# A change to a kernel

A Trainium2 kernel in raw Bass. Each change is traced through the code before it is run; then its result is given, and at the end why.

## The inputs

From the reference program:

~~~python
D_MODEL = 1024
BATCH = 1
SEQ = 256
DEPTH = 4
N_MIXERS = 3
N_MLA_LAYERS = (DEPTH + 2) // 3
N_SWA_LAYERS = (DEPTH + 1) // 3
N_FOX_LAYERS = DEPTH // 3
BLOCK = 128
NEG_INF = -1e30
RMS_EPS = 1e-6
LN_EPS = 1e-5
DEEPNORM_ALPHA = (2 * DEPTH) ** 0.25
DEEPNORM_BETA = (8 * DEPTH) ** -0.25
MLA_HEADS = 16
MLA_NOPE_DIM = 64
MLA_ROPE_DIM = 32
MLA_V_DIM = 64
MLA_Q_RANK = 384
MLA_KV_RANK = 256
ROPE_THETA = 10000.0
MLA_WIDTH = MLA_HEADS * MLA_V_DIM
MLA_IN = MLA_Q_RANK + MLA_KV_RANK + MLA_ROPE_DIM + MLA_WIDTH
SWA_Q_HEADS = 16
SWA_KV_HEADS = 4
SWA_GROUP = SWA_Q_HEADS // SWA_KV_HEADS
SWA_HEAD_DIM = 64
WINDOW = 128
SWA_WIDTH = SWA_Q_HEADS * SWA_HEAD_DIM
SWA_KV_WIDTH = SWA_KV_HEADS * SWA_HEAD_DIM
SWA_IN = 2 * SWA_WIDTH + 2 * SWA_KV_WIDTH
FOX_HEADS = 16
FOX_HEAD_DIM = 64
FOX_WIDTH = FOX_HEADS * FOX_HEAD_DIM
FOX_IN = 4 * FOX_WIDTH + FOX_HEADS
DEPTH_2 = 1
POOL_WINDOWS = (2, 4, 8, 16)
POOL_GROUPS = len(POOL_WINDOWS)
POOL_WIDTH = D_MODEL // 2
EPS = 1e-6
def setup_inputs(seed=0):
    out = dict(first_inputs(seed))
    for name, value in second_inputs(seed + 1).items():
        if name != "x":
            out[name + "_2"] = value
    return out
def setup_inputs(seed=0):
    import zlib
    import numpy as np
    out = dict(_drawn_inputs(seed))
    spreads = {}
    factors = {'mla_q_norm': 8.0,
     'mla_kv_norm': 8.0,
     'swa_sinks': 8.0,
     'b_ada_2': 4.449,
     'norm_mix_g_2': 8.0,
     'pool_scale_2': 3.227,
     'norm_ffn_g_2': 23.878,
     'norm_final_g_2': 7.813}
    for name, (base, spread) in spreads.items():
        noise = np.random.default_rng([zlib.crc32(name.encode()), seed]).standard_normal(out[name].shape)
        drawn = base * np.exp(spread * noise) if base else spread * noise
        out[name] = jnp.asarray(drawn.astype(out[name].dtype))
    for name, factor in factors.items():
        out[name] = (out[name] * factor).astype(out[name].dtype)
    return out
~~~

## The kernel

This version passes the check below. Parts that the changes do not touch are left out, as marked.

~~~python
import concourse.bass as bass
import numpy as np
from concourse import mybir
from contextlib import ExitStack
F32 = mybir.dt.float32
F32R = mybir.dt.float32r
U32 = mybir.dt.uint32
ALU = mybir.AluOpType
ACT = mybir.ActivationFunctionType
AX = mybir.AxisListType
P = 128
S = 256
B = S // P
D = 1024
KD = D // P
DEPTH = 4
# ... lines 17 to 20 left out
HEADS = 16
HD = 64
Q_RANK, KV_RANK, ROPE = 384, 256, 32
MLA_DK = HD + ROPE
MLA_IN = Q_RANK + KV_RANK + ROPE + D
LATENT = Q_RANK + KV_RANK
MLA_GATE = LATENT + ROPE
SWA_KV = 4
SWA_GROUP = HEADS // SWA_KV
# ... lines 30 to 38 left out
TOPK = 16
HK = PEER_HEADS * TOPK
COLS = 512
CK = 4
CHUNK = CK * COLS
PIECE = CHUNK // 2
PACE = 15
PK = CK // 2
# ... lines 47 to 52 stand in the diff
REST = X_TOK + B * D
KEPT = [("ident", P), ("iota", NKEYS), ("zeros", P)]
TABLES = KEPT + [("causal", 384), ("dist", 384), ("ones", S),
                 ("mcos", 32), ("msin", 32), ("bcos", 16), ("bsin", 16), ("headrow", HEADS)]
KEPT_W = sum(n for _, n in KEPT)
TABLE_W = sum(n for _, n in TABLES)
# ... lines 59 to 87 left out
def pool_bands():
    out = np.zeros((PG, S, S), np.float32)
    for g, w in enumerate(POOL_WINDOWS):
        for t in range(S):
            lo = max(t + 1 - w, 0)
            out[g, lo:t + 1, t] = np.float32(1.0) / np.float32(min(t + 1, w))
# ... lines 94 to 103 stand in the diff
        self.before = same[-1] if same else None
        last = plan[-1].count if plan else {"act": 0, "dve": 0}
        self.count = dict(last)
        self.pieces_done = (plan[-1].pieces_done if plan else 0) + pieces
        self.fulls = (plan[-1].fulls if plan else 0) + (pieces == 0)
        self.part_count = []
        for engine, _ in how:
            engines = ("act", "dve") if engine == "both" else (engine,)
            for e in engines:
                self.count[e] += 1
            self.part_count.append({e: self.count[e] for e in engines})
        plan.append(self)
COPY2 = [("act", "copy"), ("dve", "copy")]
SILU2 = [("act", "silu"), ("act", "silu")]
SPLIT2 = [("both", "split"), ("both", "split")]
SIGM2 = [("act", "sigmoid"), ("act", "sigmoid")]
def build(nc, x_in, stream, table_in, bands_in, ln_in, mla_norm_in, sinks_in, wf_in, bf_in, c_in, bada_in, g2_in,
          pool_w_in, pool_scale_in, aug_in, keys_in, x_spill, mod_rows, out):
    n_chunks = stream.shape[0]
    with ExitStack() as ctx:
        def sb(name, shape, dt=F32):
            return ctx.enter_context(nc.sbuf_tensor(name, shape, dt))
        def sem(name):
            return ctx.enter_context(nc.semaphore(name))
        raw = sb("raw", [P, RAW, CHUNK])
        w_hi = sb("w_hi", [P, RING, PIECE], F32R)
        w_lo = sb("w_lo", [P, RING, PIECE], F32R)
        xT_hi = sb("xT_hi", [P, KD, S], F32R)
        xT_lo = sb("xT_lo", [P, KD, S], F32R)
        arena = sb("arena", [P, ARENA])
# ... lines 134 to 150 left out
        banks = ctx.enter_context(nc.psum_tensor("banks", [P, 8, COLS], F32))
# ... lines 152 to 158 left out
        def cut(at, *dims):
            n = int(np.prod(dims))
            v = arena[:, at:at + n]
            if len(dims) == 1:
                return v
            names = "abc"[:len(dims)]
# ... lines 165 to 171 stand in the diff
        gain = cut(31232, D)
        mla = dict(h=cut(0, B, MLA_IN), q=cut(3392, B, HEADS * MLA_DK), kv=cut(6464, B, HEADS * 2 * HD),
                   k=cut(10560, B, HEADS * MLA_DK), qT=cut(13632, HEADS, S), kT=cut(17728, HEADS, S),
                   o=cut(10560, B, D), tmp=cut(27200, 4, HEADS, 16), g=cut(28224, LATENT))
        attn = dict(qT=cut(0, KD, S), kT=cut(2048, KD, S), v=cut(4096, B, D), gate=cut(6144, B, D),
# ... lines 177 to 200 left out
        plan = []
        def turn_units(dstT, tiles, width=P, how=COPY2, t_at=0):
            found = []
            for t0 in range(0, tiles, 4):
                n = min(4, tiles - t0)
                cuts = [(t_at + t0, t_at + t0 + min(n, 2))] + ([(t_at + t0 + 2, t_at + t0 + n)] if n > 2 else [])
                dst = [cut if dstT is None else dstT[0:width, cut[0]:cut[1]] for cut in cuts]
                found.append(Unit(plan, "turn", dst, how[:len(dst)], col0=t0, tiles=n, width=width))
            return found
        def split_turn_units(tiles, t_at=0):
            return turn_units(None, tiles, how=SPLIT2, t_at=t_at)
        def token_units(dst, width, how=COPY2, pieces=4, **k):
            return [Unit(plan, "token", [dst[:, b, c:min(c + COLS, width)] for b in range(B)], how,
                         cols=min(COLS, width - c), pieces=pieces, **k) for c in range(0, width, COLS)]
# ... lines 215 to 222 stand in the diff
        layers = []
        for l in range(DEPTH):
            kind = ("mla", "swa", "fox")[l % 3]
            L = dict(kind=kind, l=l)
            L["xT"] = split_turn_units(KD)
            if kind == "mla":
                L["w_in"] = token_units(mla["h"], MLA_IN)
                L["cT"] = split_turn_units(5)
                L["q_up"] = token_units(mla["q"], HEADS * MLA_DK, ktiles=3, pieces=2)
# ... lines 232 to 250 stand in the diff
            layers.append(L)
        M = dict(kind="moba", l=DEPTH)
        M["hT"] = split_turn_units(KD)
# ... lines 254 to 263 left out
        M["pool"] = [Unit(plan, "token", [moba["m"][:, b, c * COLS:(c + 1) * COLS] for b in range(B)], [("dve", "gate_pool")] * 2,
                          ktiles=4, pieces=2, col0=c) for c in range(2)]
        M["attn"] = [Unit(plan, "token", [moba["m"][:, b, c * COLS:(c + 1) * COLS] for b in range(B)], [("dve", "gate_attn")] * 2,
                          ktiles=4, pieces=2, k0=4, col0=c) for c in range(2)]
# ... lines 268 to 276 left out
        x_loaded, tables_loaded, ln_loaded, norm_loaded = sem("x_loaded"), sem("tables_loaded"), sem("ln_loaded"), sem("norm_loaded")
        spilled, keys_loaded, end_loaded = sem("spilled"), sem("keys_loaded"), sem("end_loaded")
        piece_hi, piece_lo, hidden_hi, hidden_lo = sem("piece_hi"), sem("piece_lo"), sem("hidden_hi"), sem("hidden_lo")
        fox_loaded, moba_loaded, g2_loaded, aug_loaded = sem("fox_loaded"), sem("moba_loaded"), sem("g2_loaded"), sem("aug_loaded")
        chunk_landed = [sem(f"chunk_landed{s}") for s in range(RAW)]
# ... lines 282 to 291 left out
        out_full, out_taken = sem("out_full"), sem("out_taken")
        f_abs, f_exp, aug_ready = sem("f_abs"), sem("f_exp"), sem("aug_ready")
        c_loaded, mod_stored, mod_loaded = sem("c_loaded"), sem("mod_stored"), sem("mod_loaded")
        bada_loaded, sum_cleared, ada_used = sem("bada_loaded"), sem("sum_cleared"), sem("ada_used")
        ada_summed = sem("ada_summed")
# ... lines 297 to 305 left out
        def wait_full(eng, unit):
            if unit.pieces:
                eng.wait_ge(piece_used, unit.pieces_done)
            else:
                eng.wait_ge(unit_full, unit.fulls)
        def wait_put(eng, units):
            for e in ("act", "dve"):
                counts = [part[e] for u in units for part in u.part_count if e in part]
                if counts:
                    eng.wait_ge(evac_sem[e], max(counts))
        block = ctx.enter_context(nc.Block())
# ... lines 317 to 322 stand in the diff
        @block.sync
# ... lines 324 to 351 stand in the diff
            for b in range(B):
                sp.wait_ge(rms_ready, b + 1)
                sp.dma_start(out[b * P:(b + 1) * P, :], y_end[:, b]).then_inc(stored, 16)
            sp.wait_ge(stored, 16 * B)
        @block.gpsimd
        def _(pool):
            def load(dst, src, signal):
                pool.dma_start(dst, src).then_inc(signal, 16)
# ... lines 360 to 367 left out
            for l in range(DEPTH):
                for i in range(ADA_UNITS):
                    n = ADA_UNITS * l + i
                    if l:
                        pool.wait_ge(mod_stored, 16 * ADA_UNITS * l)
# ... lines 373 to 375 left out
                if l == DEPTH - 1:
                    pool.wait_ge(out_taken, DEPTH * HEADS)
# ... lines 378 to 381 left out
                for i in range(ADA_UNITS):
                    n = ADA_UNITS * l + i
                    wait_put(pool, [layers[l]["ada"][i // 2]])
# ... lines 385 to 392 left out
            pool.wait_ge(ln_used, DEPTH)
            load(moba["bands"].rearrange("p a b n -> p (a b n)"), bands_in, moba_loaded)
            pool.wait_ge(mod_stored, 16 * DEPTH * ADA_UNITS)
# ... lines 396 to 400 left out
            pool.wait_ge(x_ready, DEPTH + 1)
            pool.dma_start(x_spill, x_tok).then_inc(spilled, 16)
# ... lines 403 to 408 left out
        def _(pe):
            piece = [0]
            def bank_free(unit):
                if unit.before is not None and unit.pair < PAIRS:
                    wait_put(pe, [unit.before])
            def take_piece():
                pe.wait_ge(piece_lo, piece[0] + 1)
                s = piece[0] % RING
                return [w[:, s].rearrange("p (k n) -> p k n", n=COLS) for w in (w_hi, w_lo)]
            def drop_piece(mm):
                piece[0] += 1
                mm.then_inc(piece_used, 1)
            def parts_product(out, stationary, moving, first, last, **k):
                pe.matmul(out, stationary[0], moving[0], start=first, stop=False, **k)
                pe.matmul(out, stationary[0], moving[1], start=False, stop=False, **k)
                return pe.matmul(out, stationary[1], moving[0], start=False, stop=last, **k)
            def project(unit, late=()):
                bank_free(unit)
                two = [bank_of(unit, 0), bank_of(unit, 1)]
                k = 0
                for _ in range(unit.pieces):
                    if k == KD // 2:
                        wait_put(pe, late)
                    w = take_piece()
                    for kt in range(min(PK, unit.ktiles - k)):
                        first, last = k == 0, k == unit.ktiles - 1
                        a = unit.k0 + k
                        if unit.kind == "token":
                            for b in range(B):
                                mm = parts_product(two[b][:, 0:unit.cols], [x[:, a, b * P:(b + 1) * P] for x in (xT_hi, xT_lo)],
                                                   [x[:, kt, 0:unit.cols] for x in w], first, last)
                        elif unit.kind == "feature":
                            for t in range(4):
                                mm = parts_product(two[t // 2][:, (t % 2) * S:(t % 2 + 1) * S],
                                                   [x[:, kt, t * P:(t + 1) * P] for x in w], [xT_hi[:, a], xT_lo[:, a]],
                                                   first and t % 2 == 0, last, skip_group_check=True)
                        else:
                            for t in range(2):
                                mm = parts_product(two[0][:, t * S:(t + 1) * S], [x[:, kt, t * P:(t + 1) * P] for x in w],
                                                   [xT_hi[:, a], xT_lo[:, a]], first and t == 0, last, skip_group_check=True)
                            for b in range(B):
                                mm = parts_product(two[1][:, b * 256:(b + 1) * 256],
                                                   [x[:, a, b * P:(b + 1) * P] for x in (xT_hi, xT_lo)],
                                                   [x[:, kt, 256:512] for x in w], first and b == 0, last, skip_group_check=True)
                        k += 1
                    drop_piece(mm)
            def turn(unit, src):
                bank_free(unit)
                for t in range(unit.tiles):
                    for b in range(B):
                        c = (unit.col0 + t) * unit.width
                        mm = pe.transpose(bank_of(unit, t // 2)[0:unit.width, (t % 2) * S + b * P:(t % 2) * S + (b + 1) * P],
# ... lines 461 to 474 stand in the diff
                    k = i % (KD // CK) * CK + j
# ... lines 476 to 483 stand in the diff
                for i in range(ADA_UNITS):
# ... lines 485 to 491 stand in the diff
                    if g >= 2:
                        pe.wait_ge(scores_taken, g - 1)
                    bank = banks[:, 4 + g % 2]
# ... lines 495 to 497 left out
                    for cols, qb, n in (((0, P), 0, P), ((P, 3 * P), 1, 2 * P)):
                        mm = pe.matmul(bank[:, cols[0]:cols[1]], qh[:, qb * P:(qb + 1) * P], kh[:, 0:n],
                                       start=(qb == 0), stop=not fox, skip_group_check=True)
                        if fox:
                            r = HD * (h % 2)
                            mm = pe.matmul(bank[:, cols[0]:cols[1]], attn["aug"][r:r + 48, h % 2, qb * P:(qb + 1) * P],
                                           aug[r:r + 48, 1, 0:n], start=False, stop=True, skip_group_check=True)
                    mm.then_inc(scores_full, 1)
                def turn_probs(h):
                    g = g0 + h
                    pe.wait_ge(probs_ready, g + 1)
                    if g >= 1:
                        pe.wait_ge(probsT_ready, g)
# ... lines 511 to 521 stand in the diff
                    pe.matmul(o[:, HD:2 * HD], pt[:, P:2 * P], v(h, 0), start=False, stop=False, skip_group_check=True)
                    pe.matmul(o[:, HD:2 * HD], pt[:, 2 * P:3 * P], v(h, 1), start=False, stop=True,
                              skip_group_check=True).then_inc(out_full, 1)
# ... lines 525 to 536 stand in the diff
            for L in layers:
                l = L["l"]
                for c, u in enumerate(L["xT"]):
# ... lines 540 to 543 left out
                if L["kind"] == "mla":
# ... lines 545 to 553 left out
                    for u in L["qT"]:
                        turn(u, mla["q"])
                    pe.wait_ge(k_built, l // 3 + 1)
                    for u in L["kT"]:
# ... lines 558 to 564 stand in the diff
                        project(u, L["xT"][1:] if i == 0 else ())
                    wait_put(pe, L["q"] + L["kv"] + L["gate"])
                    def half(h):
                        return HD * (h // SWA_GROUP % 2)
# ... lines 569 to 575 stand in the diff
                        project(u, L["xT"][1:] if i == 0 else ())
                    pe.wait_ge(wf_split, 1)
                    unit = L["f"][0]
                    bank_free(unit)
                    for k in range(KD):
                        mm = parts_product(bank_of(unit, 0)[0:HEADS, 0:S], [wf_hi[:, k], wf_lo[:, k]], [xT_hi[:, k], xT_lo[:, k]],
                                           k == 0, k == KD - 1)
                    mm.then_inc(unit_full, 1)
                    for u in L["k"] + L["v"] + L["gate"]:
                        project(u)
# ... lines 586 to 600 stand in the diff
                turn(u, moba["h"])
            wait_put(pe, M["hT"][0:1])
            for i, u in enumerate(M["u"] + M["q"] + M["k"] + M["v"] + M["gates"]):
                project(u, M["hT"][1:] if i == 0 else ())
# ... lines 605 to 608 left out
            for g in range(PG):
                for b in range(B):
                    mm = pe.matmul(bank_of(unit, g // 2)[:, (g % 2) * S:(g % 2 + 1) * S], moba["u"][:, b, g * P:(g + 1) * P],
                                   moba["bands"][:, b, g], start=(g % 2 == 0 and b == 0), stop=(b == B - 1), skip_group_check=True)
            mm.then_inc(unit_full, 1)
# ... lines 614 to 616 left out
            for g in range(PG):
                mm = pe.matmul(bank_of(unit, g // 2)[:, (g % 2) * S:(g % 2 + 1) * S], moba["pw"][:, g], moba["diffT"][:, g],
                               start=(g % 2 == 0), stop=True, skip_group_check=True)
            mm.then_inc(unit_full, 1)
# ... lines 621 to 630 left out
            pe.wait_ge(out_taken, heads_done[0])
# ... lines 632 to 636 left out
            wait_put(pe, M["oT"])
# ... lines 638 to 653 left out
            for j4, u in enumerate(E["scores"]):
# ... lines 655 to 660 left out
                mm.then_inc(unit_full, 1)
            assert piece[0] == FIRST_U and FIRST_U % RING == 0
            def first_table(j, s):
                pe.wait_ge(piece_lo, FIRST_U + j + s + 1)
# ... lines 665 to 668 left out
                mm.then_inc(piece_used, 1)
            def gates(m, s):
# ... lines 671 to 675 left out
                mm.then_inc(g_full, 1)
            def second_table(j, s):
                pe.wait_ge(piece_lo, FIRST_V + j + s + 1)
# ... lines 679 to 684 left out
                mm.then_inc(piece_used, 1)
# ... lines 686 to 690 left out
            pe.wait_ge(out_taken, heads_done[0])
            pe.wait_ge(probsT_ready, heads_done[0])
# ... lines 693 to 711 left out
        def _(act):
            order = [0]
            def link(ins):
                order[0] += 1
# ... lines 716 to 730 stand in the diff
                evacuate_only(unit)
                split_ahead(unit.pieces_done)
            def evacuate_only(unit):
                for part, (engine, how) in enumerate(unit.how):
                    if engine == "dve":
                        continue
                    wait_full(act, unit)
                    dst = unit.dst[part]
                    if how == "split":
                        dst = xT_hi[:, dst[0]:dst[1]]
                    if how == "pool_scale":
                        act.wait_ge(moba_loaded, 48)
                        for t in range(2):
                            ins = act.activation(xT_hi[:, dst[0] + t], bank_of(unit, part)[:, t * S:(t + 1) * S], ACT.Copy,
                                                 scale=moba["ps"][:, dst[0] + t:dst[0] + t + 1])
                        ins.then_inc(evac_act, 1)
                        continue
                    n = int(np.prod(dst.shape[1:]))
                    src = bank_of(unit, part)[0:dst.shape[0], 0:n]
                    if len(dst.shape) == 3:
                        src = src.rearrange("p (a n) -> p a n", a=dst.shape[1])
                    if how == "scaled":
                        act.activation(dst, src, ACT.Copy, scale=HD ** -0.5).then_inc(evac_act, 1)
                        continue
# ... lines 755 to 763 stand in the diff
                        if g >= 2:
                            act.wait_ge(probsT_full, g - 1)
                        if g >= 4:
                            act.wait_ge(out_taken, g - 3)
                        if kind == "swa":
                            act.activation(sink_exp[:, g % 4], neg_max[:, g % 4], ACT.Exp, bias=sink[:, i:i + 1])
                        for b, (lo, hi) in enumerate(((0, P), (P, 3 * P))):
                            ins = act.activation(probs[:, g % 2, lo:hi], s_sb[:, g % 2, lo:hi], ACT.Exp,
                                                 bias=neg_max[:, g % 4, b:b + 1], accum_out=row_sum[:, g % 4, b:b + 1])
                        ins.then_inc(probs_ready, 1)
                    if i >= 1:
                        g = g0 + i - 1
                        act.wait_ge(probsT_full, g + 1)
# ... lines 777 to 782 stand in the diff
                act.activation(small[:, 0:B], src, ACT.Sqrt, bias=small[:, eps:eps + 1], scale=scale).then_inc(dev_ready, 1)
            root = 0
            act.wait_ge(eps_ready, 1)
            for L in layers:
# ... lines 787 to 789 left out
                if L["kind"] == "mla":
# ... lines 791 to 798 left out
                    act.activation(small[:, 14:16], small[:, 10:12], ACT.Sqrt, bias=small[:, 5:6],
                                   scale=1.0 / KV_RANK).then_inc(squares_ready, 1)
# ... lines 801 to 807 left out
                    for b in range(B):
                        kh = mla["k"][:, b].rearrange("p (h d) -> p h d", d=MLA_DK)
                        kv = mla["kv"][:, b].rearrange("p (h d) -> p h d", d=2 * HD)
# ... lines 811 to 817 left out
                    act.activation(mla["h"][:, :, MLA_GATE:], mla["h"][:, :, MLA_GATE:], ACT.Silu).then_inc(gate_silu, 1)
# ... lines 819 to 822 left out
                else:
                    for u in L["q"]:
                        evacuate(u)
                    act.wait_ge(f_abs, 1)
                    link(act.activation(forget[:, 2], forget[:, 1], ACT.Exp, scale=-1.0))
# ... lines 828 to 835 stand in the diff
                for u in L["ada"]:
                    evacuate_only(u)
            def mean_square(x):
# ... lines 839 to 843 left out
                act.activation(small[:, 0:B], small[:, 8:8 + B], ACT.Sqrt, bias=small[:, 5:6], scale=1.0 / D).then_inc(dev_ready, 1)
            act.wait_ge(x_ready, DEPTH)
# ... lines 846 to 851 left out
            act.wait_ge(x_ready, DEPTH + 1)
# ... lines 853 to 860 left out
            def split_hidden(j, s):
                act.activation(xT_hi[:, s], hidden[:, bass.ds(j + s, 1)].rearrange("p a t -> p (a t)"), ACT.Copy).then_inc(hidden_hi, 1)
# ... lines 863 to 895 left out
            act.wait_ge(x_ready, DEPTH + 2)
            for b in range(B):
                link(act.activation(y_end[:, b], x_end[:, b], ACT.Square, accum_out=small[:, 8 + b:9 + b]))
            act.activation(small[:, 0:B], small[:, 8:8 + B], ACT.Sqrt, bias=small[:, 5:6], scale=1.0 / D).then_inc(dev_ready, 1)
        @block.vector
        def _(dve):
            order = [0]
            def link(ins):
                order[0] += 1
                ins.then_inc(dve_order, 1)
                dve.wait_ge(dve_order, order[0])
# ... lines 907 to 909 left out
            def settle():
                dve.wait_ge(dve_order, order[0])
            done = [0]
            def split_rest(s):
                dve.tensor_tensor(w_lo[:, s], raw[:, s // 2, (s % 2) * PIECE:(s % 2 + 1) * PIECE], w_hi[:, s].bitcast(F32),
# ... lines 915 to 921 stand in the diff
                    split_next()
            def evacuate(unit):
                split_ahead(unit.pieces_done - 1)
                evacuate_only(unit)
                split_ahead(unit.pieces_done)
            def evacuate_only(unit):
                for part, (engine, how) in enumerate(unit.how):
# ... lines 929 to 931 left out
                    dst = unit.dst[part]
                    bank = bank_of(unit, part)
                    if engine == "both":
                        dve.wait_ge(evac_act, unit.part_count[part]["act"])
# ... lines 936 to 962 left out
                    elif how == "gate_attn":
                        dve.wait_ge(evac_dve, unit.part_count[part]["dve"] - 1)
# ... lines 965 to 967 left out
                    elif how == "gate1":
                        dve.wait_ge(evac_dve, unit.part_count[part]["dve"] - 1)
# ... lines 970 to 972 left out
            heads_done = [0]
            gated = s_sb[:, :, :].rearrange("p a n -> p (a n)")[:, 0:COLS].unsqueeze(1)
            def ada_unit(n):
                dve.wait_ge(ada_used, 2 * n + 2)
                dve.wait_ge(bada_loaded, 16 * ADA_UNITS * (n // ADA_UNITS + 1))
# ... lines 978 to 984 stand in the diff
                        dve.wait_ge(scores_full, g0 + h - 1)
                    r = HD * (h % 2)
                    dve.tensor_scalar(attn["aug"][r:r + 48, h % 2], aug[r:r + 48, 0], const("headrow")[r:r + 48, h:h + 1], None,
# ... lines 988 to 1011 left out
                def normalise(h):
# ... lines 1013 to 1019 left out
                    for b in range(B):
# ... lines 1021 to 1023 left out
                        else:
                            ins = dve.scalar_tensor_tensor(out=o[:, b, h * HD:(h + 1) * HD], in0=src, scalar=r[:, b:b + 1],
                                                           in1=gate[:, b, h * HD:(h + 1) * HD], op0=ALU.mult, op1=ALU.mult)
                    ins.then_inc(out_taken, 1)
                if kind == "fox":
                    head_rows(0)
# ... lines 1030 to 1039 stand in the diff
                note(dve.tensor_tensor(tmp[1], x2, sin, ALU.mult))
                note(dve.tensor_tensor(tmp[2], x2, cos, ALU.mult))
                link(dve.tensor_tensor(tmp[3], x1, sin, ALU.mult))
                note(dve.tensor_tensor(x1, tmp[0], tmp[1], ALU.subtract))
# ... lines 1044 to 1096 left out
            for L in layers:
# ... lines 1098 to 1100 left out
                if L["kind"] == "mla":
# ... lines 1102 to 1113 left out
                    dve.wait_ge(tables_loaded, 16)
# ... lines 1115 to 1132 left out
                    if l == 0:
                        dve.wait_ge(fox_loaded, 48)
                        note(dve.tensor_scalar(neg_sink[:, :], sink[:, :], -1.0, None, ALU.mult))
# ... lines 1136 to 1147 stand in the diff
                    wait_put(dve, L["f"])
                    z, t = forget[:, 0], forget[:, 1]
                    link(dve.tensor_scalar(t, z, -1.0, None, ALU.mult))
# ... lines 1151 to 1158 left out
                    for r in (0, HD):
                        note(dve.tensor_scalar(aug[r + 32:r + 32 + HEADS, 0], t, 8.0, None, ALU.mult))
# ... lines 1161 to 1168 stand in the diff
            dve.wait_ge(g2_loaded, 16)
            modulate(moba["h"], gain, moba["mod"][:, 1], moba["mod"][:, 0])
# ... lines 1171 to 1189 left out
            dve.wait_ge(probs_ready, heads_done[0])
            for u in M["attn"]:
                evacuate(u)
            wait_put(dve, M["attn"])
# ... lines 1194 to 1213 left out
            for b in range(B):
# ... lines 1215 to 1260 left out
                dve.tensor_tensor(peer_exp[:, b], cv[:, b], cv[:, b, :, 0:1].broadcast_to(wide), ALU.subtract).then_inc(shifted_ready, 1)
# ... lines 1262 to 1287 left out
            def one_hot(half, m, s):
# ... lines 1289 to 1294 left out
                dve.wait_ge(key_matched, half * HALF + m + s + 1)
                dve.tensor_tensor(hot1[:, s % 2], hot1[:, s % 2], picks[2].broadcast_to(mine), ALU.mult).then_inc(hot_ready, 1)
            def gate_hidden(half, m, s):
                dve.wait_ge(g_full, half * HALF + m + s + 1)
# ... lines 1299 to 1301 left out
            def rest_of_piece(p, s):
                dve.wait_ge(piece_hi, p + s + 1)
                split_rest(s)
            def rest_of_hidden(j, s):
                dve.wait_ge(hidden_hi, j + s + 1)
                dve.tensor_tensor(xT_lo[:, s], hidden[:, bass.ds(j + s, 1)].rearrange("p a t -> p (a t)"), xT_hi[:, s].bitcast(F32),
                                  ALU.subtract).then_inc(hidden_lo, 1)
# ... lines 1309 to 1335 left out
            dve.wait_ge(piece_used, n_pieces)
# ... lines 1337 to 1347 left out
    chunks = []
    def product(w, tiles=KD, cols=None):
# ... lines 1350 to 1370 left out
    heads = [8 * (i // 4) + 4 * f + i % 4 for i in range(8) for f in range(2)]
# ... lines 1372 to 1420 left out
~~~

## The check

Each version is built for the chip and then run in the instruction-level simulator with its race detector on. The run must end, and the outputs must be finite and agree with the reference within bounds. A version can fail by a data race, a semaphore race, a deadlock, NaN or inf, wrong values, a read of memory that it has not written, or a refusal by the build. The simulator fills memory that was never written with NaN and refuses most reads of bytes that still belong to an earlier tile.

## Change 1, to the kernel above

~~~diff
--- before.py
+++ after.py
@@ -47,6 +47,7 @@
 RAW = 2
 RING = 4
 PAIRS = 2
+T_BANK = 7
 ADA_UNITS = 6 * D // COLS // DEPTH
 ARENA = NKEYS * S
 X_TOK = 22528
@@ -94,10 +95,10 @@
             out[g, t, t] -= 1.0
     return np.ascontiguousarray(out.reshape(PG, B, P, S).transpose(2, 1, 0, 3)).reshape(P, B * PG * S)
 class Unit:
-    def __init__(self, plan, kind, dst, how, ktiles=KD, cols=COLS, pieces=0, k0=0, col0=0, tiles=4, width=P, pair=None):
+    def __init__(self, plan, kind, dst, how, ktiles=KD, cols=COLS, pieces=0, k0=0, col0=0, tiles=4, width=P, pair=None, at=None):
         self.kind, self.dst, self.how = kind, dst, how
         self.ktiles, self.cols, self.pieces, self.k0, self.col0 = ktiles, cols, pieces, k0, col0
-        self.tiles, self.width = tiles, width
+        self.tiles, self.width, self.at = tiles, width, at
         self.n = len(plan)
         self.pair = self.n % PAIRS if pair is None else pair
         same = [u for u in plan if u.pair == self.pair]
@@ -165,7 +166,7 @@
             spec = {names[k]: dims[k] for k in range(1, len(dims))}
             return v.rearrange(f"p ({' '.join(names)}) -> p {' '.join(names)}", **spec)
         def bank_of(unit, part):
-            return banks[:, 2 * unit.pair + part, :]
+            return banks[:, 2 * unit.pair + part if unit.at is None else unit.at, :]
         ident = const("ident")
         x_tok = cut(X_TOK, B, D)
         ln_gb = cut(28928, 2, D)
@@ -215,8 +216,11 @@
         def feature_units(dst, tiles, how=COPY2):
             return [Unit(plan, "feature", [dst[:, t:t + 2], dst[:, t + 2:t + 4]], how, pieces=4) for t in range(0, tiles, 4)]
         def residual_units():
-            return [Unit(plan, "token", [x_tok[:, b, c:c + COLS] for b in range(B)],
-                         [("dve", "residual")] * 2, pieces=4) for c in range(0, D, COLS)]
+            return [Unit(plan, "token", [x_tok[:, b, c * COLS:(c + 1) * COLS] for b in range(B)],
+                         [("dve", "residual")] * 2, pieces=n, pair=c) for c, n in enumerate((2 * KD // PK - 1, 1))]
+        def pair_turn_units():
+            return [Unit(plan, "turn", [(t, t + 2)], SPLIT2[:1], col0=t, tiles=2, pair=PAIRS + 2, at=T_BANK)
+                    for t in range(0, KD, 2)]
         def ada_units():
             return [Unit(plan, "own", [t[0:1] for t in ada_sum[0:2]], [("act", "copy")] * 2, pair=2),
                     Unit(plan, "own", [ada_sum[2][0:1]], [("act", "copy")], pair=3)]
@@ -232,19 +236,19 @@
                 L["kv_up"] = token_units(mla["kv"], 2 * D, ktiles=2, pieces=1, k0=3)
                 L["qT"] = turn_units(mla["qT"], HEADS, MLA_DK)
                 L["kT"] = turn_units(mla["kT"], HEADS, MLA_DK)
-                L["oT"] = split_turn_units(KD)
+                L["oT"] = pair_turn_units()
             elif kind == "swa":
                 L["q"] = feature_units(attn["qT"], KD, [("act", "scaled"), ("dve", "scaled")])
                 L["kv"] = [Unit(plan, "mixed", [attn["kT"][:, 0:2], attn["v"][:, :, 0:256]], COPY2, pieces=4)]
                 L["gate"] = token_units(attn["gate"], D, SILU2)
-                L["oT"] = split_turn_units(KD)
+                L["oT"] = pair_turn_units()
             else:
                 L["q"] = feature_units(attn["qT"], KD)
                 L["f"] = [Unit(plan, "own", [forget[:, 0]], [("dve", "add_bias")])]
                 L["k"] = feature_units(attn["kT"], KD)
                 L["v"] = token_units(attn["v"], D)
                 L["gate"] = token_units(attn["gate"], D, SILU2)
-                L["oT"] = split_turn_units(KD)
+                L["oT"] = pair_turn_units()
             L["chunks"] = (plan[-1].pieces_done - (layers[-1]["out"][-1].pieces_done if layers else 0)) // 2
             L["out"] = residual_units()
             L["ada"] = ada_units()
@@ -317,6 +321,30 @@
         ADA_CHUNKS = ADA_UNITS * KD // CK
         ADA_LANDED = 16 * DEPTH * ADA_CHUNKS // RAW
         n_pieces = 2 * (n_chunks - DEPTH * ADA_CHUNKS)
+        transfers, place_of = [], {}
+        split = summed = at = 0
+        for L in layers:
+            first_ada = at + L["chunks"]
+            first_out = first_ada + ADA_CHUNKS
+            for n in range(at, first_ada):
+                place_of[split], place_of[split + 1] = (len(transfers), 0), (len(transfers), 1)
+                split += 2
+                transfers.append((n, "split", split))
+            L["first_piece"] = split
+            for ks in range(KD // CK):
+                for c in range(D // COLS):
+                    for j in range(CK // PK):
+                        place_of[split + 2 * j + c] = (len(transfers), j)
+                    transfers.append((first_out + KD // CK * c + ks, "split", split + 3 + c))
+                split += 4
+                if ks == 0:
+                    L["ada_place"] = len(transfers)
+                    for n in range(ADA_CHUNKS):
+                        summed += 1
+                        transfers.append((first_ada + n, "sum", summed))
+            at = first_out + KD // CK * (D // COLS)
+        for p in range(split, n_pieces):
+            place_of[p] = (p // PK + DEPTH * ADA_CHUNKS, p % PK)
         FIRST_U = n_pieces - 2 * NKEYS
         FIRST_V = n_pieces - NKEYS
         HALF = NKEYS // 2
@@ -324,28 +352,13 @@
         def _(sp):
             sp.dma_start(x_tok, x_in.rearrange("(b p) d -> p b d", p=P)).then_inc(x_loaded, 16)
             sp.dma_start(kept[:, :], table_in[:, 0:KEPT_W]).then_inc(kept_loaded, 16)
-            split, summed, at = 0, 0, 0
-            freed = []
-            for L in layers:
-                first_ada = at + L["chunks"]
-                out_chunks = [first_ada + ADA_CHUNKS + n for n in range(2 * D // COLS)]
-                weights = list(range(at, first_ada)) + out_chunks[0:RING // PK]
-                order = [("split", n) for n in weights] + [("sum", first_ada + n) for n in range(ADA_CHUNKS)]
-                order += [("split", n) for n in out_chunks[RING // PK:]]
-                at = out_chunks[-1] + 1
-                for use, n in order:
-                    if len(freed) >= RAW:
-                        sp.wait_ge(*freed[-RAW])
-                    sp.dma_start(raw[:, len(freed) % RAW], stream[n]).then_inc(chunk_landed[len(freed) % RAW], 16)
-                    if use == "split":
-                        split += 2
-                        freed.append((piece_lo, split))
-                    else:
-                        summed += 1
-                        freed.append((ada_used, summed))
-                    if len(freed) == RAW:
-                        sp.dma_start(arena[:, REST:REST + TABLE_W - KEPT_W], table_in[:, KEPT_W:]).then_inc(tables_loaded, 16)
-            with sp.Fori(at // RAW, n_chunks // RAW) as turn:
+            for n, (chunk, use, done) in enumerate(transfers):
+                if n >= RAW:
+                    sp.wait_ge(piece_lo if transfers[n - RAW][1] == "split" else ada_used, transfers[n - RAW][2])
+                sp.dma_start(raw[:, n % RAW], stream[chunk]).then_inc(chunk_landed[n % RAW], 16)
+                if n == RAW - 1:
+                    sp.dma_start(arena[:, REST:REST + TABLE_W - KEPT_W], table_in[:, KEPT_W:]).then_inc(tables_loaded, 16)
+            with sp.Fori(len(transfers) // RAW, n_chunks // RAW) as turn:
                 for s in range(RAW):
                     sp.wait_ge(piece_lo, 2 * RAW * turn - 2 * RAW + 2 * s + 2 - 2 * DEPTH * ADA_CHUNKS)
                     sp.dma_start(raw[:, s], stream[RAW * turn + s]).then_inc(chunk_landed[s], 16)
@@ -461,14 +474,10 @@
                                           src[:, b, c:c + unit.width], ident)
                 mm.then_inc(unit_full, 1)
             heads_done = [0]
-            landed_place, place = [], 0
-            for L in layers:
-                landed_place += [place + L["chunks"] + RING // PK + n for n in range(ADA_CHUNKS)]
-                place += L["chunks"] + ADA_CHUNKS + 2 * D // COLS
-            summed = [0]
             def ada_chunk(i):
-                n, place = summed[0], landed_place[summed[0]]
-                if n == 0:
+                l, i = i // ADA_CHUNKS, i % ADA_CHUNKS
+                place = layers[l]["ada_place"] + i
+                if i % 2 == 0:
                     pe.wait_ge(c_silu, 1)
                 pe.wait_ge(chunk_landed[place % RAW], 16 * (place // RAW + 1))
                 for j in range(CK):
@@ -476,8 +485,25 @@
                     mm = pe.matmul(banks[32 * j:32 * (j + 1), i // (KD // CK)], c_col[:, k:k + 1].broadcast_to([P, 32]),
                                    raw[:, place % RAW, j * COLS:(j + 1) * COLS], start=(k < CK), stop=(k >= KD - CK),
                                    tile_position=(0, 32 * j), skip_group_check=True)
-                summed[0] += 1
                 mm.then_inc(ada_used, 1)
+            half_taken = []
+            def out_half(L, h):
+                u, k = L["out"][h // 2 % 2], 2 * (h // 4) + h % 2
+                if k == 0:
+                    bank_free(u)
+                    pe.wait_ge(ada_summed, ADA_UNITS * (L["l"] + 1))
+                if h % 4 == 0:
+                    wait_put(pe, [L["oT"][h // 4]])
+                if h % 2 == 0:
+                    half_taken[:] = take_piece()
+                for b in range(B):
+                    mm = parts_product(bank_of(u, b), [x[:, k, b * P:(b + 1) * P] for x in (xT_hi, xT_lo)],
+                                       [w[:, h % 2] for w in half_taken], k == 0, k == KD - 1, skip_group_check=True)
+                if h % 2 == 1:
+                    drop_piece(mm)
+            def turn_part(L, j, o):
+                pe.wait_ge(out_taken, HEADS * L["l"] + 4 * j + 4)
+                turn(L["oT"][j], o)
             def ada_rows(l):
                 pe.wait_ge(ada_summed, ADA_UNITS * (l + 1))
                 pe.wait_ge(out_taken, heads_done[0])
@@ -485,7 +511,7 @@
                     mm = pe.matmul(banks[:, 4 + i], const("ones")[:, 0:P], ada_sum[i], start=True, stop=True)
                     if i:
                         mm.then_inc(unit_full, 1)
-            def attention(heads, q, k, v, fox=False, ada=0):
+            def attention(heads, q, k, v, fox=False, L=None, turned=None):
                 g0 = heads_done[0]
                 def scores(h):
                     g = g0 + h
@@ -511,11 +537,12 @@
                     for c in range(3):
                         mm = pe.transpose(banks[:, 6, c * P:(c + 1) * P], probs[:, g % 2, c * P:(c + 1) * P], ident)
                     mm.then_inc(probsT_full, 1)
-                def outputs(h):
+                def outputs(h, turned_before):
                     g = g0 + h
                     pe.wait_ge(probsT_ready, g + 1)
                     if g >= 1:
                         pe.wait_ge(out_taken, g)
+                    wait_put(pe, turned_before)
                     o = banks[:, 7, 0:2 * HD]
                     pt = probsT[:, g % 2]
                     pe.matmul(o[:, 0:HD], pt[:, 0:P], v(h, 0), start=True, stop=True, skip_group_check=True)
@@ -525,12 +552,16 @@
                 for i in range(heads + 2):
                     if i < heads:
                         scores(i)
-                    if i % 2 == 1 and i // 2 < ada:
-                        ada_chunk(i // 2)
+                    if L is not None and 6 <= i < heads and i % 4 == 2:
+                        turn_part(L, i // 4 - 1, turned)
                     if 1 <= i <= heads:
                         turn_probs(i - 1)
+                    if L is not None and 1 <= i <= ADA_CHUNKS:
+                        ada_chunk(ADA_CHUNKS * L["l"] + i - 1)
+                    if L is not None and 7 <= i <= heads:
+                        out_half(L, i - 7)
                     if i >= 2:
-                        outputs(i - 2)
+                        outputs(i - 2, L["oT"][i // 4 - 1:i // 4] if L is not None and 6 <= i < heads and i % 4 == 2 else ())
                 heads_done[0] += heads
             pe.wait_ge(x_loaded, 16)
             pe.wait_ge(kept_loaded, 16)
@@ -558,7 +589,7 @@
                         turn(u, mla["k"])
                     wait_put(pe, L["qT"] + L["kT"])
                     attention(HEADS, lambda h: mla["qT"][0:MLA_DK, h], lambda h: mla["kT"][0:MLA_DK, h],
-                              lambda h, b: mla["kv"][:, b, 2 * HD * h + HD:2 * HD * (h + 1)], ada=ADA_CHUNKS)
+                              lambda h, b: mla["kv"][:, b, 2 * HD * h + HD:2 * HD * (h + 1)], L=L, turned=mla["o"])
                     o = mla["o"]
                 elif L["kind"] == "swa":
                     for i, u in enumerate(L["q"] + L["kv"] + L["gate"]):
@@ -569,7 +600,7 @@
                     attention(HEADS,
                               lambda h: attn["qT"][half(h):half(h) + HD, h // 8 * 4 + h % 4],
                               lambda h: attn["kT"][half(h):half(h) + HD, h // 8],
-                              lambda h, b: attn["v"][:, b, HD * (h // SWA_GROUP):HD * (h // SWA_GROUP + 1)], ada=ADA_CHUNKS)
+                              lambda h, b: attn["v"][:, b, HD * (h // SWA_GROUP):HD * (h // SWA_GROUP + 1)], L=L, turned=attn["o"])
                     o = attn["o"]
                 else:
                     for i, u in enumerate(L["q"]):
@@ -586,15 +617,12 @@
                     wait_put(pe, L["q"] + L["k"] + L["v"] + L["gate"])
                     attention(HEADS, lambda h: attn["qT"][HD * (h % 2):HD * (h % 2 + 1), h // 2],
                               lambda h: attn["kT"][HD * (h % 2):HD * (h % 2 + 1), h // 2],
-                              lambda h, b: attn["v"][:, b, HD * h:HD * (h + 1)], fox=True, ada=ADA_CHUNKS)
+                              lambda h, b: attn["v"][:, b, HD * h:HD * (h + 1)], fox=True, L=L, turned=attn["o"])
                     o = attn["o"]
-                pe.wait_ge(out_taken, heads_done[0])
-                pe.wait_ge(ada_summed, ADA_UNITS * (l + 1))
-                for u in L["oT"]:
-                    turn(u, o)
-                wait_put(pe, L["oT"][0:1])
-                for i, u in enumerate(L["out"]):
-                    project(u, L["oT"][1:] if i == 0 else ())
+                out_half(L, 10)
+                turn_part(L, 3, o)
+                for h in range(11, 2 * KD):
+                    out_half(L, h)
                 ada_rows(l)
             for c, u in enumerate(M["hT"]):
                 pe.wait_ge(h_half, c + 1)
@@ -716,15 +744,17 @@
                 ins.then_inc(act_order, 1)
                 act.wait_ge(act_order, order[0])
             done = [0]
-            def split_piece(p, s, ada_landed=ADA_LANDED):
-                act.wait_ge(chunk_landed[s // 2], 4 * p + 16 + ada_landed)
+            def split_piece(p, s):
+                act.wait_ge(chunk_landed[s // 2], 4 * p + 16 + ADA_LANDED)
                 act.activation(w_hi[:, s], raw[:, s // 2, (s % 2) * PIECE:(s % 2 + 1) * PIECE], ACT.Copy).then_inc(piece_hi, 1)
             def split_ahead(pieces):
                 while done[0] < pieces + RING:
                     if done[0] >= RING:
                         act.wait_ge(piece_used, done[0] - RING + 1)
-                    earlier = sum(done[0] >= L["out"][0].pieces_done - L["out"][0].pieces + RING for L in layers)
-                    split_piece(done[0] // RING * RING, done[0] % RING, earlier * ADA_LANDED // DEPTH)
+                    place, half = place_of[done[0]]
+                    act.wait_ge(chunk_landed[place % RAW], 16 * (place // RAW + 1))
+                    act.activation(w_hi[:, done[0] % RING], raw[:, place % RAW, half * PIECE:(half + 1) * PIECE],
+                                   ACT.Copy).then_inc(piece_hi, 1)
                     done[0] += 1
             def evacuate(unit):
                 split_ahead(unit.pieces_done - 1)
@@ -755,9 +785,11 @@
                     fn = {"copy": ACT.Copy, "split": ACT.Copy, "silu": ACT.Silu, "sigmoid": ACT.Sigmoid}[how]
                     act.activation(dst, src, fn).then_inc(evac_act, 1)
             heads_done = [0]
-            def attention(heads, kind):
+            def attention(heads, kind, L=None):
                 g0 = heads_done[0]
                 for i in range(heads + 1):
+                    if L is not None and 6 <= i < heads and i % 4 == 2:
+                        evacuate_only(L["oT"][i // 4 - 1])
                     if i < heads:
                         g = g0 + i
                         act.wait_ge(max_ready, g + 1)
@@ -777,6 +809,8 @@
                         if g >= 2:
                             act.wait_ge(out_full, g - 1)
                         act.activation(probsT[:, g % 2], banks[:, 6, 0:384], ACT.Copy).then_inc(probsT_ready, 1)
+                    if L is not None and i >= 8 and i % 2 == 0:
+                        split_ahead(L["first_piece"] + (i - 6) // 2)
                 heads_done[0] += heads
             def deviation(n, scale, eps, src):
                 act.wait_ge(var_ready, n)
@@ -828,8 +862,8 @@
                     act.activation(forget[:, 2], forget[:, 2], ACT.Ln, bias=1.0).then_inc(f_exp, 1)
                     for u in L["k"] + L["v"] + L["gate"]:
                         evacuate(u)
-                attention(HEADS, L["kind"])
-                for u in L["oT"] + L["out"]:
+                attention(HEADS, L["kind"], L)
+                for u in L["oT"][3:] + L["out"]:
                     evacuate(u)
                 root += 1
                 deviation(root, 1.0, 4, mean_var[:, :, 1])
@@ -915,7 +949,10 @@
                                   ALU.subtract).then_inc(piece_lo, 1)
             def split_next():
                 dve.wait_ge(piece_hi, done[0] + 1)
-                split_rest(done[0] % RING)
+                place, half = place_of[done[0]]
+                s = done[0] % RING
+                dve.tensor_tensor(w_lo[:, s], raw[:, place % RAW, half * PIECE:(half + 1) * PIECE], w_hi[:, s].bitcast(F32),
+                                  ALU.subtract).then_inc(piece_lo, 1)
                 done[0] += 1
             def split_ahead(pieces):
                 while done[0] < pieces + RING:
@@ -978,7 +1015,7 @@
                 t = ada_sum[n % ADA_UNITS]
                 dve.scalar_tensor_tensor(out=t, in0=banks[:, n % ADA_UNITS], scalar=1.0 / 32, in1=t, op0=ALU.mult,
                                          op1=ALU.add).then_inc(ada_summed, 1)
-            def attention(heads, kind, scale, o, gate, ada=None):
+            def attention(heads, kind, scale, o, gate, L=None):
                 g0 = heads_done[0]
                 def head_rows(h):
                     if h >= 2:
@@ -1030,10 +1067,14 @@
                 for i in range(heads + 2):
                     if i < heads:
                         scale_mask(i)
+                    if L is not None and i % 2 == 1 and 1 <= i // 2 <= ADA_UNITS:
+                        ada_unit(ADA_UNITS * L["l"] + i // 2 - 1)
+                    if L is not None and 6 <= i < heads and i % 4 == 2:
+                        evacuate_only(L["oT"][i // 4 - 1])
                     if i >= 2:
                         normalise(i - 2)
-                    if ada is not None and i % 4 == 0 and 1 <= i // 4 <= ADA_UNITS:
-                        ada_unit(ADA_UNITS * ada + i // 4 - 1)
+                    if L is not None and i >= 8 and i % 2 == 0:
+                        split_ahead(L["first_piece"] + (i - 6) // 2)
                 heads_done[0] += heads
             def rotate(x1, x2, cos, sin, tmp, last):
                 note(dve.tensor_tensor(tmp[0], x1, cos, ALU.mult))
@@ -1136,12 +1177,12 @@
                         link(dve.tensor_copy(wf_hi[:, :, :], wf[:, :, :]))
                         dve.tensor_tensor(wf_lo[:, :, :], wf[:, :, :], wf_hi[:, :, :].bitcast(F32), ALU.subtract).then_inc(wf_split, 1)
                     dve.wait_ge(gate_silu, l // 3 + 1)
-                    attention(HEADS, "mla", float(MLA_DK ** -0.5), mla["o"], mla["h"][:, :, MLA_GATE:], l)
+                    attention(HEADS, "mla", float(MLA_DK ** -0.5), mla["o"], mla["h"][:, :, MLA_GATE:], L)
                 elif L["kind"] == "swa":
                     for u in L["q"] + L["kv"] + L["gate"]:
                         evacuate(u)
                     wait_put(dve, L["gate"])
-                    attention(HEADS, "swa", HD ** -0.5, attn["o"], attn["gate"], l)
+                    attention(HEADS, "swa", HD ** -0.5, attn["o"], attn["gate"], L)
                 else:
                     for u in L["q"] + L["f"]:
                         evacuate(u)
@@ -1161,8 +1202,8 @@
                         note(dve.tensor_scalar(aug[r:r + HEADS, 1], t, -8.0, None, ALU.mult))
                     wait_put(dve, L["gate"])
                     settle()
-                    attention(HEADS, "fox", HD ** -0.5, attn["o"], attn["gate"], l)
-                for u in L["oT"]:
+                    attention(HEADS, "fox", HD ** -0.5, attn["o"], attn["gate"], L)
+                for u in L["oT"][3:]:
                     evacuate(u)
                 layer_norm(l)
             dve.wait_ge(mod_loaded, 16)
~~~

### Trace

1. The hunks, in order.
 - Constant `T_BANK = 7`.
 - `Unit` gains `at`; `bank_of` uses it.
 - `residual_units`: pairs 0 and 1, pieces 7 and 1. `pair_turn_units`: four turn units per layer, one part each, pair 4, bank 7.
 - `oT` uses them in all three layer kinds.
 - `transfers` and `place_of` are built; `first_piece` and `ada_place` are set.
 - SP walks `transfers`, then keeps its `Fori`.
 - `ada_chunk` takes a global index; `out_half` and `turn_part` are new (banks 0-3, bank 7, xT_hi/xT_lo, piece_used).
 - PE attention interleaves them; `outputs` waits for turned parts. The tail of the layer is replaced.
 - ACT: `split_ahead` uses `place_of`; attention evacuates oT and splits ahead.
 - DVE: the same, and `ada_unit` moves to i = 3, 5, 7.

2. Constants: ADA_UNITS = 6*1024/512/4 = 3, ADA_CHUNKS = 3*8/4 = 6, PK = 2. The out tail has 4 chunks, 8 pieces.
 Pieces before the tail: mla 16+6+4 = 26 (13 chunks), swa 8+4+8 = 20 (10), fox 32 (16). Layer totals with 6 ada and 4 out: 23, 20, 26, 23. So `len(transfers)` = 92, and `split` ends at 2*(92-24) = 136.

3. Units and counts. Out unit 0 owns pieces first+0, 2, 4, 6, so its pieces_done is first+7; unit 1 ends at first+8. That matches counts 7 and 1. The oT units have one "both" part each, so evac_act and evac_dve rise by 1 per unit in plan order; they are evacuated 0, 1, 2 inside attention, 3 after it, then out. No other evacuation falls between, so these counts close.

4. `out_half` indices. h = 0,1: u0, k 0,1, piece 0. h = 2,3: u1, k 0,1, piece 1. h = 4: u0, k 2, piece 2. h = 8: u0, k 4, piece 4. h = 15: u1, k 7, piece 7. `place_of[split + 2 * j + c]` puts pieces 0 and 2 in the c = 0 chunk, halves 0 and 1, holding k 0-1 and 2-3. The weights match. `wait_put(pe, [L["oT"][h // 4]])` covers tiles 2(h//4) and +1, which are the k used.

5. Banks 0-2: can out products overwrite ada sums? The last ada chunk is PE i = 6; `ada_unit` for bank 2 is DVE i = 7. `out_half(L, 0)` comes at i = 7 and h = 2 is the other first k; both wait `ada_summed` 3(l+1). DVE at i = 7 needs scores(7), issued by PE before the out half, and ada_used from i = 6. No cycle, and the banks are clean.

6. Bank 7: outputs against turns. At i = 6 `turn_part(L, 0)` waits out_taken 16l+4, met by normalise(3) at DVE i = 5; outputs 0-3 are all that was issued. outputs(4) then waits `L["oT"][0:1]`. At i = 10 the slice is [1:2] with out_taken 8; at i = 14 it is [2:3] with 12. Part 3 waits 16, and h = 12 waits for its evacuation. The columns turned, 256j to 256j+255, are heads 4j to 4j+3. The bank is ordered both ways.

7. Could xT tiles be overwritten while a projection reads them? ACT writes xT_hi after unit_full of the turn, issued behind the projections. The Trainium skill's TensorE page says matmuls complete in program order, so this closes.

8. Deadlock by the new split. ACT at i = 8 splits piece first+4 and waits piece_used first+1, given by h = 1 at PE i = 8. That PE trip needs probs_ready 8 and probsT_ready 7, both from ACT i = 7. At i = 10 the wait is first+2 against h = 3; at i = 12 first+3 against h = 5; at i = 14 first+4 against h = 7; at i = 16 first+5 against h = 9. Each is in the same PE trip, right after the turn_probs that ACT needs. DVE waits for piece_hi after its own scale_mask. At i = 10 ACT evacuates oT[1] before probs, and PE's turn there needs only DVE i = 9. No cycle.

9. Ada transfers: after the two ks = 0 chunks, the six ada chunks reuse both slots, waiting on piece_lo first+3 and first+4, which are met before attention. ks = 1 waits on the fifth and sixth sums of the layer, PE i = 5 and i = 6. They land for i = 8.

10. Inside the static SP loop, is a slot reused only after both its pieces are split? The c = 0 chunk carries done = `split + 3 + c` = split+3, because its second half is piece split+2; c = 1 carries split+4. Right for every trip of the list.

11. The hand-over to the `Fori`. Its wait is unchanged: `sp.wait_ge(piece_lo, 2 * RAW * turn - 2 * RAW + 2 * s + 2 - 2 * DEPTH * ADA_CHUNKS)`. First trip, turn = 92//2 = 46: s = 0 gives 184-4+0+2-48 = 134; s = 1 gives 136.
 What did slot 0 hold last? Layer 3, ks = 1 has split = 132: c = 0 is place 90 (slot 0) with `place_of[132]` = (90, 0) and `place_of[134]` = (90, 1); c = 1 is place 91 with pieces 133 and 135. The entry for place 90 says done = 135. The `Fori` waits for 134 only.
 piece_lo = 134 means pieces 0 to 133 are split. Piece 134 still has to be read from `raw[:, 0, PIECE:]`. For s = 1, 136 is right.

12. Does another wait hold SP back? Between the wait and `sp.dma_start(raw[:, s], stream[RAW * turn + s])` there is nothing, and chunk 92 overwrites all of slot 0. Layer 3 has first_piece = 128. Piece 133 (first+5) is split at i = 10, and piece_lo reaches 134 there. Piece 134 (first+6) is split at i = 12, since `split_ahead(first_piece + 3)` waits piece_used 131, given by h = 5 at PE i = 12. ACT reads raw for w_hi, and DVE reads it again for w_lo, both after the DMA may start. Their chunk_landed wait is 16*46 = 736, already met by place 90, so it does not order them with the new load.
 With the old consecutive order, slot 0 held pieces 132 and 133, and 134 was exact; the interleaving broke that for the last pair.

13. Later trips: turn = 47, s = 0 waits 188-4+2-48 = 138. Slot 0 then holds pieces 136 and 137 (`place_of[p] = (p // PK + 24, p % PK)`), so 138 is correct. The fault is confined to one load. Piece 134 may also get chunk 92's data, so wrong out weights in layer 3 would follow, but the unordered access comes first.

14. Weighing: bank 7 sharing, evacuation counts and splits inside attention close. The first `Fori` load of slot 0 waits one piece too few, on every schedule, about two heads before the readers. A DMA write to raw slot 0 is unordered with ACT's and DVE's reads of piece 134. The forecast is a data race in SBUF; wrong values rank second.

Verdict before the run: it fails with a data race (chance of passing: 4 in 100).

### Result

The version failed with a data race.

~~~text
RaceCondition: Single-core race (core 0)
READ(raw) without proper synchronization with prior op WRITE(raw) that updates chunk_landed0 to 752, but this READ only waited on chunk_landed0 >= 736. The prior op is SDMA packets on HWDGE queue of SP (qSPDynamicHW) engines 0,1,2,3,4,5,6,7,8,9,10,11,12,13,14,15 (#95 on engine 0).
Prior Instruction I-253 :  SP DMACopy out=[dt.float32@raw_set:[[4096, 128], [1, 2048]], R64[SP_bcreg0_lo:SP_bcreg0_hi]] in=[dt.float32@stream_set:R[SP_tmp_251][[2048, 128], [1, 2048]], R64[SP_bcreg0_lo:SP_bcreg0_hi]] queue=qSPDynamicHW mode=Copy oob_is_err=True cce_op=AluOpType.bypass single_packet=False ant_dge_precooked=True  update:S[chunk_landed0]+=16
Current Instruction I-7017 : ACT Activation wait:S[chunk_landed0]>=736 out=[dt.float32r@w_hi_set+2048:[[4096, 128], [1, 1024]]] in=[dt.float32@raw_set+1024:[[4096, 128], [1, 1024]], 0, 1, 0] func=ActivationFunctionType.Copy  update:S[piece_hi]++1
~~~

## Trying a fix

Step 11 found it: the load raising chunk_landed0 to 752 is the first Fori load of slot 0, and ACT's read at raw+1024, waiting for 736, is piece 134. SP needs piece_lo 135 once, as place 90 records; later trips are exact, so one wait before the loop suffices.

~~~diff
--- before.py
+++ after.py
@@ -359,4 +359,5 @@
                 if n == RAW - 1:
                     sp.dma_start(arena[:, REST:REST + TABLE_W - KEPT_W], table_in[:, KEPT_W:]).then_inc(tables_loaded, 16)
+            sp.wait_ge(piece_lo, transfers[-RAW][2])
             with sp.Fori(len(transfers) // RAW, n_chunks // RAW) as turn:
                 for s in range(RAW):
~~~

transfers[-RAW] is place 90 with count 135, so both reads of piece 134 precede the load. Slot 1 already waits for 136. The new wait cannot form a cycle: pieces 128 to 135 all landed at places up to 91, already issued, and piece 134 needs only piece_used 131. Evacuation counts, bank 7 and the attention interleaving close in the printed lines; the remaining risk is a conflict in a left-out line that the first race hid. Chance of passing: 86 in 100.

The patched version passed the check.

The pass confirms that one wait for 135 before the loop closes the race, and that no second fault showed in the simulator; the patched version was not run on a chip. It cures the fault and gives up only the early load that was the fault. The first trip's own wait for 134 becomes redundant. Another place is the list: two more entries in `transfers` would start the `Fori` at turn 47.

## Why change 1 failed

The rule comes from the code's counts: a raw slot is free only when both pieces it really holds are split. Before change 1, slot 0 held the consecutive pieces 132 and 133 at the hand-over, so the same `Fori` line was exact. A chip would be exposed too: the Trainium skill's DMA page says that DMA engines do not wait on semaphores, so only a wait on the issuing sequencer can hold the load back.

The trace in hindsight. The forecast was right, by the real cause. Steps 11 and 12 decided it: done = 135 for place 90 against a wait of 134, and a landing wait of 736 that place 90 had already met. The patched version's pass, with only this hand-over changed, supports the closings on bank 7, the ada sums and the splits inside attention for the simulator. The wrong out weights in step 13 were not observed, since the run stopped at the race; they stay a possible result of the same early load.

To carry over. When a change reorders which pieces share a staging slot, recompute the wait at the hand-over from an unrolled list to an unchanged loop formula: compare the formula's first trip with the last piece that each slot really holds.
